# A change to a kernel

A Trainium2 kernel in Tile. Each change is traced through the code before it is run; then its result is given, and at the end why.

## The inputs

From the reference program:

~~~python
D_MODEL = 2048
BATCH = 1
SEQ = 256
DEPTH = 1
DIFF_HEADS = 8
DIFF_D = 64
NSA_HEADS = 8
NSA_KV = 2
NSA_GROUP = NSA_HEADS // NSA_KV
NSA_DK = 128
NSA_DV = 128
CMP_LEN = 32
CMP_STRIDE = 16
CMP_HIDDEN = 256
SLC_LEN = 64
SLC_TOPK = 16
WINDOW = 512
N_BUCKETS = 32
MAX_DISTANCE = 128
D_FF = 5632
CONV_W = 3
Q_BLOCK = 128
EPS = 1e-6
NEG = -1e30
FORCE = 1e30
TINY = 1e-30
DIFF_QK = DIFF_HEADS * 2 * DIFF_D
DIFF_V = DIFF_HEADS * 2 * DIFF_D
NSA_Q = NSA_HEADS * NSA_DK
NSA_K = NSA_KV * NSA_DK
NSA_V = NSA_KV * NSA_DV
N_GATES = NSA_HEADS * 3
SPLIT_SIZES = (DIFF_QK, DIFF_QK, DIFF_V, NSA_Q, NSA_K, NSA_V, NSA_K, NSA_V, NSA_K, NSA_V, N_GATES)
IN_COLS = 2 * DIFF_QK + DIFF_V + NSA_Q + 3 * (NSA_K + NSA_V) + N_GATES
MIX_WIDTH = DIFF_HEADS * 2 * DIFF_D + NSA_HEADS * NSA_DV
ATTN_WIDTH = D_MODEL // 2
HEAD_DIM = 64
N_Q_HEADS = ATTN_WIDTH // HEAD_DIM
N_KV_HEADS = 2
GROUP = N_Q_HEADS // N_KV_HEADS
KV_WIDTH = N_KV_HEADS * HEAD_DIM
WINDOW_2 = 128
BLOCK = 128
def setup_inputs(seed=0):
    out = dict(first_inputs(seed))
    for name, value in second_inputs(seed + 1).items():
        if name != "x":
            out[name + "_2"] = value
    return out
def setup_inputs(seed=0):
    import zlib
    import numpy as np
    out = dict(_drawn_inputs(seed))
    spreads = {}
    factors = {'lambda_q2': 8.0,
     'cmp_pos_k': 8.0,
     'conv_b': 5.884,
     'rnn_lb_logits_2': 8.0,
     'rnn_norm_gain_2': 3.908}
    for name, (base, spread) in spreads.items():
        noise = np.random.default_rng([zlib.crc32(name.encode()), seed]).standard_normal(out[name].shape)
        drawn = base * np.exp(spread * noise) if base else spread * noise
        out[name] = __import__('jax').numpy.asarray(drawn.astype(out[name].dtype))
    for name, factor in factors.items():
        out[name] = (out[name] * factor).astype(out[name].dtype)
    return out
~~~

## The kernel

This version passes the check below. Parts that the changes do not touch are left out, as marked.

~~~python
import math
from collections import deque
from contextlib import ExitStack
import numpy as np
import concourse.bass as bass
import concourse.tile as tile
from concourse import mybir
from concourse._compat import with_exitstack
from concourse.masks import make_identity
F32 = mybir.dt.float32
F32R = mybir.dt.float32r
U8 = mybir.dt.uint8
AF = mybir.ActivationFunctionType
ALU = mybir.AluOpType
AX = mybir.AxisListType
PSUM = bass.MemoryType.PSUM
P = 128
S = 256
D = 2048
KT = D // P
D_FF = 5632
D_FF2 = 8192
NEG = -1e30
# ... lines 24 to 29 stand in the diff
    ("pre_mix", 16), ("pre_ffn", 16), ("mix_pre2", 16), ("mlp_pre2", 16), ("subln", 1),
    ("conv_w", 3 * 88), ("conv_b", 88), ("attn_gain", 8), ("lb", 16), ("rnn_gain", 1),
    ("pos_k", 32), ("pos_v", 32),
):
# ... lines 34 to 37 left out
LEVELS = (64, 32, 16, 8, 4, 2, 1)
@with_exitstack
def tile_two_blocks(ctx, tc, x, xt, w_in, w_out, w_up, w_down, w1k, w2k, w1v, w2v, w_in2, w_out2, w_up2, w_down2,
                    cvec, lamv, tline, post1, post2, post3, post4, sinks, cmask, dist, hmask, vmask, out, dbg=None):
    nc = tc.nc
    V, A, G, T = nc.vector, nc.scalar, nc.gpsimd, nc.tensor
    def dump(name, ap):
        if dbg is not None and name in dbg:
            nc.gpsimd.dma_start(dbg[name], ap)
    con = ctx.enter_context(tc.tile_pool(name="con", bufs=1))
    big = ctx.enter_context(tc.tile_pool(name="big", bufs=1))
    wp = ctx.enter_context(tc.tile_pool(name="wp", bufs=3))
    sm = ctx.enter_context(tc.tile_pool(name="sm", bufs=4))
    acc = ctx.enter_context(tc.tile_pool(name="acc", bufs=4, space=PSUM))
    att = ctx.enter_context(tc.tile_pool(name="att", bufs=4, space=PSUM))
# ... lines 53 to 64 stand in the diff
    def psum_acc():
# ... lines 66 to 71 stand in the diff
        side.extend(steps)
        credit[1] = len(side) / over
    def pump():
        credit[0] = min(credit[0] + credit[1], 4.0)
        while side and credit[0] >= 1.0:
            credit[0] -= 1.0
            side.popleft()()
    def flush():
        while side:
            side.popleft()()
    def skewed(items):
        n = max(len(i) for i in items)
        out = []
        for i in range(len(items) + n - 1):
            for st in range(n):
                j = i - st
                if 0 <= j < len(items) and st < len(items[j]):
# ... lines 89 to 95 stand in the diff
        i0 = 0
        while i0 < len(ks):
            n = 1
            while n < gmax and i0 + n < len(ks) and ks[i0 + n] == ks[i0] + n:
                n += 1
            raw = wp.tile([P, 4 * WMAX], F32, name="raw", tag="raw")
# ... lines 102 to 116 stand in the diff
                    ahead.popleft()()
                kp = {"wh": (wp, "wh"), "wl": (wp, "wl")} if keep is None else {"wh": keep, "wl": keep}
                h, l = [kp[n_][0].tile([P, 2 * WMAX], F32R, name=n_, tag=kp[n_][1]) for n_ in ("wh", "wl")]
                r = raw[:, i * nco:(i + m) * nco]
                A.copy(h[:, :m * nco], r)
                V.tensor_tensor(l[:, :m * nco], r, h[:, :m * nco].bitcast(F32), op=ALU.subtract)
                for j in range(m):
                    yield i0 + i + j, h[:, j * nco:(j + 1) * nco], l[:, j * nco:(j + 1) * nco]
                    if main:
                        pump()
            i0 += n
    def mm_b(ps, xh, xl, kt, h, l, ntile, first, last):
        for j in range(ntile):
# ... lines 130 to 132 left out
            e = last and (j % 2 == 1 or j == ntile - 1)
            T.matmul(o, hj, xh[:, kt, :], start=f, stop=False, skip_group_check=True)
            T.matmul(o, hj, xl[:, kt, :], start=False, stop=False, skip_group_check=True)
            T.matmul(o, lj, xh[:, kt, :], start=False, stop=e, skip_group_check=True)
    def mm_a(ps, ht, lt, h, l, first, last):
        T.matmul(ps, ht, h, start=first, stop=False)
        T.matmul(ps, lt, h, start=False, stop=False)
# ... lines 140 to 152 stand in the diff
        for i, h, l in stream(w, [r[0] for r in rows], c0, nco):
            for t in range(2):
# ... lines 155 to 164 stand in the diff
                    parts = kept[c0] = []
                    for i, h, l in stream(w, [r[0] for r in rows], c0, nco, keep=keep):
                        parts.append((h, l))
                        mm_a(ps, rows[i][1][:, tok(t)], rows[i][2][:, tok(t)], h, l, i == 0, i == n - 1)
                else:
                    for i, (h, l) in enumerate(kept[c0]):
                        mm_a(ps, rows[i][1][:, tok(t)], rows[i][2][:, tok(t)], h, l, i == 0, i == n - 1)
                evac(t, ps, c0, nco)
    def rstd_into(r, ss, n):
        V.tensor_scalar(r, ss, 1.0 / n, EPS, op0=ALU.mult, op1=ALU.add)
        G.tensor_tensor(r, r, nhalf[:, :r.shape[1]], op=ALU.pow)
    def rstd_of(ss, n, width):
# ... lines 177 to 186 stand in the diff
        ss = sm.tile([P, 8], F32, name="ss", tag="ss")
        r = sm.tile([P, 2], F32, name="rc", tag="rc", bufs=2)
        rb = big.tile([P, S], F32, name="rb", tag="rb")
        def chunk(c):
            def f():
                if post is None:
                    for kt in (c * 2, c * 2 + 1):
                        split_evac(xh[:, kt, :], xl[:, kt, :], first[kt // 4][:, kt % 4, :], col(gain, kt))
                else:
                    ys, ry = post
                    for t in range(2):
                        xc = xs[:, t, c * S:(c + 1) * S]
                        V.scalar_tensor_tensor(xc, ys[c // 2][:, t, (c % 2) * S:(c % 2 + 1) * S], ry[t], xc,
                                               op0=ALU.mult, op1=ALU.add)
                    ps = psum_att()
                    for t in range(2):
                        for i in range(2):
                            kt = c * 2 + i
                            T.transpose(ps[:, i * S + t * P:i * S + (t + 1) * P], xs[:, t, kt * P:(kt + 1) * P], ident)
                    for i in range(2):
                        kt = c * 2 + i
# ... lines 208 to 216 stand in the diff
            for t in range(2):
                A.activation(junk[:, :512], xs[:, t, c * 512:(c + 1) * 512], AF.Square, accum_out=ss[:, t * 4 + c:t * 4 + c + 1])
        def rms():
            s2 = sm.tile([P, 2], F32, name="s2", tag="s2")
            V.tensor_reduce(s2, ss.rearrange("p (t c) -> p t c", t=2), axis=AX.X, op=ALU.add)
            rstd_into(r, s2, D)
            ps = psum_att()
            for t in range(2):
                d = sm.tile([P, P], F32, name="rd", tag="rd", bufs=2)
                V.tensor_scalar(d, ones[:, :P], r[:, t:t + 1], None, op0=ALU.mult)
# ... lines 227 to 232 stand in the diff
    def bc(ap, n):
        return ap.unsqueeze(1).to_broadcast([P, n, S])
    def half(ps):
        return ps.rearrange("p (a s) -> p a s", a=2)
    class OutProj:
        def __init__(self, pool, w, gpost):
            self.pool, self.w, self.ys = pool, w, None
            self.grow = []
            for i in range(2):
# ... lines 242 to 248 stand in the diff
            ys, grow = self.ys, self.grow
            if not last:
                for c in range(4):
                    def evac(t, ps, c=c):
                        if first:
                            A.copy(ys[c][:, t, :], ps)
                        else:
                            V.tensor_tensor(ys[c][:, t, :], ps, ys[c][:, t, :], op=ALU.add)
                    block_a(self.w, rows, c * 512, 512, evac)
# ... lines 258 to 271 stand in the diff
                    V.tensor_reduce(s1, ss[t][:, :len(cuts)], axis=AX.X, op=ALU.add)
                    r.append(rstd_of(s1, D, 1)[:, 0:1])
# ... lines 274 to 280 stand in the diff
    with ExitStack() as c1:
        pb = c1.enter_context(tc.tile_pool(name="pb1", bufs=10))
        pm = c1.enter_context(tc.tile_pool(name="pm1", bufs=1))
        pw = c1.enter_context(tc.tile_pool(name="pw1", bufs=3))
        def b4(name):
            return pb.tile([P, 4, S], F32, name=name, tag="b4")
        xf = [b4("xf") for _ in range(4)]
        def load_xt(k, n):
            for g in range(k // 4, (k + n + 3) // 4):
# ... lines 290 to 328 stand in the diff
            T.matmul(ps[:, P:384], q[:, P:S], k, start=True, stop=True)
        def softmax_parts(ps, nT, mn, s, e, i0):
            for t, (o, n, b0) in enumerate(TILES):
                V.tensor_tensor_reduce(e[:, o:o + n], ps[:, o:o + n], nT[:, b0:b0 + n], 1.0, 3.0e38,
                                       ALU.add, ALU.min, mn[:, i0 + t:i0 + t + 1])
            for t, (o, n, _) in enumerate(TILES):
                A.activation(e[:, o:o + n], e[:, o:o + n], AF.Exp, bias=mn[:, i0 + t:i0 + t + 1], scale=-1.0,
                             accum_out=s[:, i0 + t:i0 + t + 1])
        def transposed(e, name):
            pt = psum_att()
            for j in range(3):
                T.transpose(pt[:, j * P:(j + 1) * P], e[:, j * P:(j + 1) * P], ident)
            eT = pw.tile([P, 384], F32, name=name, tag="eT", bufs=4)
            A.copy(eT, pt[:, :384])
            return eT
        def evac_q(dst, scale_b):
# ... lines 345 to 361 stand in the diff
                st["s"] = sm.tile([P, 4], F32, name="s", tag="s")
                st["e"] = []
                ps2 = [psum_att() for _ in range(2)]
                rows = [slice(64 * m, 64 * m + 64) for m in range(2)]
                for m in range(2):
                    T.matmul(ps2[m][:, 0:P], q[rows[m], j, 0:P], k[rows[m], j, 0:P], start=True, stop=True)
                for m in range(2):
                    T.matmul(ps2[m][:, P:384], q[rows[m], j, P:S], k[rows[m], j, :], start=True, stop=True)
                for m in range(2):
                    e = pw.tile([P, 384], F32, name="e", tag=f"e{m}", bufs=2)
                    softmax_parts(ps2[m], tt[:, j, :], st["mn"], st["s"], e, 2 * m)
                    st["e"].append(e)
            def s1():
# ... lines 375 to 379 left out
                V.scalar_tensor_tensor(cf, s[:, 0:2], nlam, rs[:, 2:4], op0=ALU.mult, op1=ALU.mult)
                for t, (o, n, _) in enumerate(TILES):
                    V.scalar_tensor_tensor(es[0][:, o:o + n], es[1][:, o:o + n], cf[:, t:t + 1], es[0][:, o:o + n],
                                           op0=ALU.mult, op1=ALU.add)
                st["aT"] = transposed(es[0], "aT")
            def s2():
                aT, rs = st["aT"], st["rs"]
                po = psum_att()
                vc = slice(j * P, (j + 1) * P)
# ... lines 389 to 392 left out
                for t in range(2):
                    A.activation(junk[:, :P], po[:, tok(t)], AF.Square, scale=rs[:, t:t + 1], accum_out=so[:, t:t + 1])
                r2 = rstd_of(so, 128, 2)
                on = st["on"] = pw.tile([P, S], F32, name="on", tag="on", bufs=2)
# ... lines 397 to 399 left out
            def s3():
                pt = psum_att()
                for t in range(2):
                    T.transpose(pt[:, tok(t)], st["on"][:, tok(t)], ident)
                split_evac(dh, dl, pt[:, :S], sg8)
            return [s0, s1, s2, s3]
        kcT = pm.tile([P, 32], F32, name="kcT")
        vcb = pm.tile([P, 8, P], F32, name="vcb")
        def compress(i, kv, w1, w2, pos):
            bt = pb.tile([P, 32, 2, 16], F32, name="bt", tag="b4")
            G.memset(bt[:, :, :, 15:16], 0.0)
            for g in range(2):
                src = kv[:, 2 * i + g, :]
                win = bass.AP(tensor=src.tensor, offset=src.offset, ap=[list(src.ap[0]), [1, 32], [16, 15]])
                po_ = cv[:, _CV[pos]:_CV[pos] + 32].unsqueeze(2).to_broadcast([P, 32, 15])
                V.tensor_tensor(bt[:, :, g, 0:15], win, po_, op=ALU.add)
            bh = pb.tile([P, 32, 32], F32R, name="bh", tag="b4")
            bl = pb.tile([P, 32, 32], F32R, name="bl", tag="b4")
            btv = bt.rearrange("p l g c -> p l (g c)")
# ... lines 419 to 434 stand in the diff
            def s0():
                pt = psum_att()
                for j in range(2):
                    T.transpose(pt[:, j * 32:(j + 1) * 32], st["hs"][:, j * P:(j + 1) * P], ident[:32, :32])
                st["hT"] = pm.tile([P, 2, 32], F32, name="hT", tag="hT")
                V.tensor_copy(st["hT"], pt[:, :64].rearrange("p (a b) -> p a b", a=2))
            def s1():
                hT = st["hT"]
                po = psum_att()
                if i == 0:
                    for j in range(2):
                        T.matmul(po[:, :32], w2s[:, j, :], hT[:, j, :], start=j == 0, stop=j == 1)
                    V.tensor_copy(kcT, po[:, :32])
                else:
                    hr = pm.tile([P, 2, 2, 4, 16], F32, name="hr")
                    for j in range(2):
                        V.tensor_copy(hr[:, j], hT[:, j, :].rearrange("p (g c) -> p g c", g=2).unsqueeze(2)
                                      .to_broadcast([P, 2, 4, 16]))
                    hrv = hr.rearrange("p j g h c -> p j (g h c)")
                    for g in range(2):
                        for j in range(2):
# ... lines 456 to 462 stand in the diff
            ps = [psum_acc() for _ in range(3)]
            for i, h, l in stream(w_in, range(KT), c0, nco):
                mm_b(ps[:1], xh, xl, i, h, l, 2, i == 0, i == KT - 1)
                for t in range(2):
                    mm_a(ps[1 + t][:, :nco - 256], xh[:, i, tok(t)], xl[:, i, tok(t)], h[:, 256:], l[:, 256:],
                         i == 0, i == KT - 1)
            V.tensor_tensor(t_[:, 0:2, :], half(ps[0]), bc(rb, 2), op=ALU.mult)
            for t in range(2):
                A.mul(t_[:, 2 + t, :], ps[1 + t][:, :256], rc[:, t:t + 1])
                if nco > 512:
                    A.activation(gt[:, t, :], ps[1 + t][:, 256:280], AF.Sigmoid, scale=rc[:, t:t + 1])
            return t_
        pcT = pm.tile([P, 2, S], F32, name="pcT")
        def cmp_scores(nq, g):
            st = {}
            def s0():
                pc = st["pc"] = pm.tile([P, 2, 4, 16], F32, name="pc", tag="pc", bufs=2)
                ps = psum_att()
# ... lines 481 to 484 left out
                for t in range(2):
                    c = pc[:, t]
                    V.scalar_tensor_tensor(c, ps[:, t * 64:(t + 1) * 64].rearrange("p (h c) -> p h c", h=4), -1.0,
                                           cmn[:, t, :].unsqueeze(1).to_broadcast([P, 4, 16]), op0=ALU.mult, op1=ALU.add)
                c = pc.rearrange("p t h c -> p (t h) c")
                mx = sm.tile([P, 8], F32, name="mx", tag="mx")
                V.tensor_reduce(mx, c, axis=AX.X, op=ALU.max)
                V.tensor_tensor(c, c, mx.unsqueeze(2).to_broadcast([P, 8, 16]), op=ALU.subtract)
                A.activation(c, c, AF.Exp)
            def s1():
# ... lines 495 to 510 left out
        def nsa_head(h, nq, tt, branches):
            g, j = h // 4, h % 4
            st = {"e": [], "pT": []}
            def s0():
                for bi, (kvt, _) in enumerate(branches):
                    mn = sm.tile([P, 2], F32, name="mn", tag="mn")
                    s = sm.tile([P, 2], F32, name="s", tag="s")
                    ps = psum_att()
                    scores(ps, nq[:, j, :], kvt[:, g, :])
                    e = pw.tile([P, 384], F32, name="e", tag=f"e{bi}", bufs=2)
                    softmax_parts(ps, tt[:, j, :], mn, s, e, 0)
                    st["e"].append((e, s))
            def s1():
                for (e, s), (_, b) in zip(st["e"], branches):
# ... lines 525 to 528 left out
                    for t, (o, n, _) in enumerate(TILES):
                        V.tensor_scalar(e[:, o:o + n], e[:, o:o + n], rs[:, t:t + 1], None, op0=ALU.mult)
                    st["pT"].append(transposed(e, "pT"))
            def s2():
                po = psum_att()
                T.matmul(po[:, :S], vcb[:64, h, :], pcT[:64, g, :], start=True, stop=False)
                for i, (pT, (kvt, _)) in enumerate(zip(st["pT"], branches)):
                    v = kvt[:, 2:4, g * P:(g + 1) * P]
                    T.matmul(po[:, :S], v[:, 0, :], pT[:, 0:S], start=False, stop=False)
                    T.matmul(po[:, P:S], v[:, 1, :], pT[:, S:384], start=False, stop=i == 1)
                A.copy(mh[:, 4 + h, :], po[:, :S])
# ... lines 540 to 550 stand in the diff
            nq = b4("nq")
            block_b(w_in, 3072 + g * 512, 512, xh, xl, evac_q(nq, rbn))
            if g == 0:
                flush()
            tt = load_T(8 + 4 * g)
# ... lines 556 to 578 stand in the diff
            ah = pa.tile([P, 4, S], F32R, name="ah", tag="ah")
            al = pa.tile([P, 4, S], F32R, name="al", tag="al")
            A.copy(ah, y)
            V.tensor_tensor(al, y, ah.bitcast(F32), op=ALU.subtract)
            act[g] = (ah, al)
            if len(todo) > 1 and g == todo[0][-1] + 1:
                down(todo.pop(0), False)
        return down(todo[0], True)
    with ExitStack() as c2:
        pf = c2.enter_context(tc.tile_pool(name="pf1", bufs=11))
        pa = c2.enter_context(tc.tile_pool(name="pa1", bufs=5))
        op = OutProj(pf, w_down, post2)
        def up(g):
            ab = []
            for u in range(2):
                y = pf.tile([P, 4, S], F32, name="cy", tag="b4")
                def evac(b, ps):
                    z = pf.tile([P, 2, S], F32, name="z", tag="z", bufs=3)
                    V.tensor_tensor(z, half(ps), bc(rb, 2), op=ALU.mult)
                    for i in range(2):
                        j = 2 * b + i
                        ch = u * 44 + g * 4 + j
                        w = [col("conv_w", q_ * 88 + ch) for q_ in range(3)]
                        A.activation(y[:, j, :], z[:, i, :], AF.Identity, bias=col("conv_b", ch), scale=w[2])
                        for q_ in (1, 0):
                            d = 2 - q_
                            V.scalar_tensor_tensor(y[:, j, d:], z[:, i, :S - d], w[q_], y[:, j, d:],
                                                   op0=ALU.mult, op1=ALU.add)
                block_b(w_up, u * D_FF + g * 512, 512, xh, xl, evac)
# ... lines 608 to 613 left out
        xh, xl, rc, rb = to_xT("mix_pre2", res)
    dump("x2", xs)
    with ExitStack() as c3:
        pb = c3.enter_context(tc.tile_pool(name="pb2", bufs=11))
        pm = c3.enter_context(tc.tile_pool(name="pm2", bufs=1))
        pw = c3.enter_context(tc.tile_pool(name="pw2", bufs=2))
        def b4(name):
            return pb.tile([P, 4, S], F32, name=name, tag="b4")
        mh = pm.tile([P, 12, S], F32R, name="mh")
        ml = pm.tile([P, 12, S], F32R, name="ml")
# ... lines 624 to 648 left out
            def f(b, ps):
                V.tensor_tensor(dst[:, 2 * b:2 * b + 2, :], half(ps), bc(sb, 2), op=ALU.mult)
            return f
        def recur(hf, fl, qr):
# ... lines 653 to 670 left out
                def f():
                    E = st[L] = b4("E")
                    bv, ev = runs(bb, L), runs(E, L)
                    ref = bv[:, :, L - 1:L].to_broadcast([P, 4 * S // (2 * L), L])
                    G.tensor_tensor(ev[:, :, L:], bv[:, :, L:], ref, op=ALU.subtract)
                    G.tensor_tensor(ev[:, :, :L], ref, bv[:, :, :L], op=ALU.subtract)
                    A.activation(E, E, AF.Exp)
                    V.tensor_tensor(ev[:, :, L:], ev[:, :, L:], runs(qr, L)[:, :, L:], op=ALU.mult)
                    V.tensor_tensor(ev[:, :, :L], ev[:, :, :L], runs(ky, L)[:, :, :L], op=ALU.mult)
                return f
            def products(L):
                def f():
                    E = st.pop(L)
                    ps = psum_att()
                    if L == P:
                        for j in range(4):
                            T.matmul(ps[:, j * P:(j + 1) * P], E[:, j, 0:P], E[:, j, P:S], start=True, stop=True)
                        A.copy(at[:, 2], ps.rearrange("p (h s) -> p h s", h=4))
                        return
                    for b in range(2):
                        for j in range(4):
                            eb = E[:, j, b * P:(b + 1) * P]
                            up = eb.rearrange("p (n l) -> p n l", l=2 * L)[:, :, L:]
                            T.matmul(ps[:, (b * 4 + j) * 64:(b * 4 + j + 1) * 64], eb, up, start=True, stop=True)
                    dst = at[:, 0:2].rearrange("p b h s -> p (b h) s")
                    src = ps.rearrange("p (m t) -> p m t", m=8)
                    if L == 64:
                        A.copy(dst[:64, :, 64:], src[:64])
                    else:
                        li = LEVELS.index(L) - 1
                        V.copy_predicated(dst.rearrange("p m (n l) -> p m n l", l=2 * L)[:, :, :, L:],
                                          hm[:, li, :].unsqueeze(1).to_broadcast([P, 8, 64])
                                          .rearrange("p m (n l) -> p m n l", l=L),
                                          src.rearrange("p m (n l) -> p m n l", l=L))
                return f
            def diagonal(b):
                def f():
                    ps = psum_att()
                    for j in range(4):
                        T.matmul(ps[:, tok(j)], ky[:, j, tok(b)], qr[:, j, tok(b)], start=True, stop=True)
                    V.copy_predicated(at[:, b], dg.unsqueeze(1).to_broadcast([P, 4, P]), ps.rearrange("p (h s) -> p h s", h=4))
                return f
            lv = (128,) + LEVELS
            steps = [gates, sums, decays(lv[0]), diagonal(0), diagonal(1)]
# ... lines 715 to 720 left out
        def window_heads(hg, qa, kd, va):
# ... lines 722 to 727 left out
            def head(i):
                h = hg * 4 + i
                d = {}
                def s0():
# ... lines 732 to 734 left out
                    rows = slice(64 * (h % 2), 64 * (h % 2) + 64)
# ... lines 736 to 746 left out
                def s1():
# ... lines 748 to 763 left out
            def end():
                mn, s = st["mn"], st["s"]
                es = sm.tile([P, 8], F32, name="es", tag="es")
                V.tensor_tensor(es.rearrange("p (i t) -> p i t", t=2), mn.rearrange("p (i t) -> p i t", t=2),
                                nsk[:, hg * 4:hg * 4 + 4].unsqueeze(2).to_broadcast([P, 4, 2]), op=ALU.subtract)
                A.activation(es, es, AF.Exp)
                V.tensor_tensor(s, s, es, op=ALU.add)
                V.reciprocal(s, s)
                sv = s.rearrange("p (i t) -> p i t", t=2)
                for t in range(2):
                    V.tensor_tensor(ao[t][:, hg * 256:(hg + 1) * 256].rearrange("p (i d) -> p i d", i=4),
                                    st["ex"].rearrange("p i (t d) -> p i t d", t=2)[:, :, t, :],
                                    sv[:, :, t:t + 1].to_broadcast([P, 4, 64]), op=ALU.mult)
            return [head(i) for i in range(4)]
        def window_out():
            def norm():
                so = sm.tile([P, 2], F32, name="so", tag="so")
                sq = sm.tile([P, 2, 2], F32, name="sq", tag="sq")
# ... lines 782 to 789 left out
                def f():
                    pt = psum_att()
                    for t in range(2):
                        T.transpose(pt[:, tok(t)], ao[t][:, j * P:(j + 1) * P], ident)
                    split_evac(mh[:, j, :], ml[:, j, :], pt[:, :S], col("attn_gain", j))
                return f
            return [norm] + [tr(j) for j in range(8)]
        def recur_out(j, at, iv, gv, dh, dl):
            st = {}
            def s0():
# ... lines 800 to 812 left out
            def s1():
# ... lines 814 to 840 left out
        for g in range(2):
            for m in range(2):
                if g == m:
                    A.copy(kd[64 * m:64 * m + 64, g, :], kvt[64 * m:64 * m + 64, 0, :])
# ... lines 845 to 847 left out
        pt = psum_att()
        for t in range(2):
            T.transpose(pt[:, tok(t)], kvt[:, 1, tok(t)], ident)
        A.copy(va, pt[:, :S].rearrange("p (t c) -> p t c", t=2))
        qa = q_block(0)
        side_add(skewed(window_heads(0, qa, kd, va) + window_heads(1, qa, kd, va)), 46)
        fq = f_and_q(1)
        flush()
        ats[1], steps = recur(1, *fq)
        side_add(steps, 46)
        qa = q_block(1)
        iv = [natural(3328, AF.Copy)]
        side_add(skewed(window_heads(2, qa, kd, va) + window_heads(3, qa, kd, va)) + window_out(), 46)
        iv.append(natural(3328 + 512, AF.Copy))
        gv = [natural(4352, AF.Silu)]
        side_add(skewed([recur_out(j, ats[0], iv[0], gv[0], mh[:, 8 + j, :], ml[:, 8 + j, :]) for j in range(4)]), 16)
        gv.append(natural(4352 + 512, AF.Silu))
        flush()
        m2 = big.tile([P, KT, S], F32R, name="m2", tag="xh")
        op = OutProj(pb, w_out2, post3)
        side_add(skewed([recur_out(j, ats[1], iv[1], gv[1], m2[:, j, :], m2[:, 4 + j, :]) for j in range(4)]), 40)
        op.part(rows_of(0, 12, mh, ml))
        flush()
        dump("mh2", mh.bitcast(F32))
        dump("m22", m2[:, :8].bitcast(F32))
# ... lines 873 to 879 stand in the diff
            y = pf.tile([P, 4, S], F32, name="uy", tag="b4")
            def evac(b, ps):
                V.scalar_tensor_tensor(y[:, 2 * b:2 * b + 2, :], half(ps), 0.0, bc(rb, 2), op0=ALU.max, op1=ALU.mult)
# ... lines 883 to 894 stand in the diff
    large = 16 + (np.log(nf / np.float32(16)) / np.float32(math.log(8.0)) * np.float32(16)).astype(np.int32)
    return np.where(n < 16, n, np.minimum(large, 31))
def _lay_out(inp):
    g = {k: np.ascontiguousarray(v) for k, v in inp.items()}
    f = np.float32
    cols = []
    def add(a):
        cols.append(np.ascontiguousarray(a, dtype=f))
    def tiles(v):
        return v.reshape(-1, P).T
    add(tiles(g["pre_mix_norm"][0]))
    add(tiles(g["pre_ffn_norm"][0]))
    add(tiles(g["mix_pre_gain_2"][0]))
    add(tiles(g["mlp_pre_gain_2"][0]))
    add(tiles(g["diff_subln"][0]))
    for j in range(3):
        add(tiles(g["conv_w"][0, j]))
    add(tiles(g["conv_b"][0]))
    add(tiles(g["attn_out_gain_2"][0]))
    for j in range(2):
        add(tiles(g["rnn_lb_logits_2"][j]))
    add(tiles(g["rnn_norm_gain_2"][0]))
    add(g["cmp_pos_k"][0].T)
    add(g["cmp_pos_v"][0].T)
    cvec = np.concatenate(cols, axis=1)
    lamv = np.stack([g["lambda_q1"][0], g["lambda_q2"][0], g["lambda_k1"][0], g["lambda_k2"][0]]).reshape(1, 256)
    delta = 128 + np.arange(P)[:, None] - np.arange(S)[None]
    tline = np.concatenate([g["rel_bias"], np.full((1, 16), NEG, f)], axis=0)[np.where(delta >= 0, _bucket(delta), 32)].transpose(2, 0, 1)
    q = np.arange(S)
    c = np.arange(16)
    cm = ((16 * c[None] + 31 <= q[:, None]) & (c[None] < 15)).astype(f)
    cmask = cm.reshape(2, P, 16).transpose(1, 0, 2)
# ... lines 927 to 931 left out
    vmask = (np.arange(P)[:, None] // 16 == np.arange(8)[None]).astype(f)
# ... lines 933 to 940 left out
def kernel(**inputs):
# ... lines 942 to 947 left out
    for i, a in enumerate(_lay_out(inputs)):
        arrays[f"in_{i}_dram"] = a
        args.append(nc.dram_tensor(f"in_{i}_dram", a.shape, _mybir.dt.from_np(a.dtype), kind="ExternalInput").ap())
    args.append(nc.dram_tensor("out_0_dram", (S, D), F32, kind="ExternalOutput").ap())
# ... lines 952 to 955 left out
~~~

## The check

Each version is built for the chip and then run in the instruction-level simulator with its race detector on. The run must end, and the outputs must be finite and agree with the reference within bounds. A version can fail by a data race, a semaphore race, a deadlock, NaN or inf, wrong values, a read of memory that it has not written, or a refusal by the build. The simulator fills memory that was never written with NaN and refuses most reads of bytes that still belong to an earlier tile. Tile gives a tile its slot at its first write; tiles of one tag take their slots in the order in which the code first writes them, while other ready work may be reordered; a deadlock over slots is found when the kernel is built.

## Change 1, to the kernel above

~~~diff
--- before.py
+++ after.py
@@ -24,6 +24,10 @@
 TINY = 1e-30
 EPS = 1e-6
 WMAX = 512
+WARM = 8
+NR = 4
+APART = 2
+APART2 = 3
 _CV = {}
 _n = 0
 for _name, _w in (
@@ -53,12 +57,13 @@
     cv = con.tile([P, NCV], F32, name="cv")
     xs = big.tile([P, 2, D], F32, name="xs")
     nc.sync.dma_start(cv[:, :KT], cvec[:, :KT])
+    ones = con.tile([P, S], F32, name="ones")
+    V.memset(ones, 1.0)
     ident = con.tile([P, P], F32, name="ident")
     make_identity(nc, ident)
     nhalf = con.tile([P, 16], F32, name="nhalf")
     G.memset(nhalf, -0.5)
-    ones = con.tile([P, S], F32, name="ones")
-    G.memset(ones, 1.0)
+    junk = con.tile([P, 512], F32, name="junk")
     def col(name, i=0):
         o = _CV[name] + i
         return cv[:, o:o + 1]
@@ -66,6 +71,10 @@
         return acc.tile([P, 512], F32, name="pacc", tag="acc")
     def psum_att():
         return att.tile([P, 512], F32, name="patt", tag="att")
+    A.copy(junk[:, :S], ones)
+    warm = psum_att()
+    for _ in range(WARM):
+        T.matmul(warm[:, :S], ones[:, :P], ones, start=True, stop=True)
     side = deque()
     credit = [0.0, 0.0]
     def side_add(steps, over):
@@ -89,7 +98,7 @@
                     out.append(items[j][st])
         return out
     ahead = deque()
-    early = deque()
+    loads = deque()
     def stream(w, ks, c0, nco, main=True, keep=None):
         gmax = min(8, 4 * WMAX // nco)
         pmax = min(4, 2 * WMAX // nco)
@@ -102,15 +111,12 @@
             rv = raw[:, :n * nco].rearrange("p (k c) -> p k c", k=n)
             r0 = ks[i0] * P
             src = w[r0:r0 + n * P, c0:c0 + nco].rearrange("(k p) c -> p k c", p=P)
-            if len(early) == 5:
-                nc.sync.dma_start(rv[:, :2], src[:, :2])
-                early.popleft()()
-                nc.sync.dma_start(rv[:, 2:], src[:, 2:])
-                early.popleft()()
-            else:
-                nc.sync.dma_start(rv, src)
-            if early:
-                early.popleft()()
+            cut = loads.popleft() if loads else [n]
+            for a in cut:
+                if callable(a):
+                    a()
+                else:
+                    nc.sync.dma_start(rv[:, a[0]:a[1]] if a != n else rv, src[:, a[0]:a[1]] if a != n else src)
             for i in range(0, n, pmax):
                 m = min(pmax, n - i)
                 if main and ahead:
@@ -140,13 +146,19 @@
         T.matmul(ps, ht, l, start=False, stop=last)
     def tok(t):
         return slice(t * P, (t + 1) * P)
-    def block_b(w, c0, nco, xh, xl, evac):
+    def block_b(w, c0, nco, xh, xl, evac, before=None):
         nt = nco // P
         ps = [psum_acc() for _ in range((nt + 1) // 2)]
         for i, h, l in stream(w, range(KT), c0, nco):
             mm_b(ps, xh, xl, i, h, l, nt, i == 0, i == KT - 1)
-        for b, p in enumerate(ps):
-            evac(b, p)
+        def end():
+            for b, p in enumerate(ps):
+                evac(b, p)
+        if before == "wait":
+            return end
+        if before:
+            before()
+        end()
     def block_a(w, rows, c0, nco, evac):
         ps = [psum_acc()[:, :nco] for _ in range(2)]
         n = len(rows)
@@ -155,10 +167,12 @@
                 mm_a(ps[t], rows[i][1][:, tok(t)], rows[i][2][:, tok(t)], h, l, i == 0, i == n - 1)
         for t in range(2):
             evac(t, ps[t])
-    def blocks_apart(w, rows, cuts, evac, keep):
+    def blocks_apart(w, rows, cuts, evac, keep, between=None):
         n = len(rows)
         kept = {}
         for t in range(2):
+            if t == 1 and between:
+                between()
             for c0, nco in cuts:
                 ps = (psum_acc if t == 0 else psum_att)()[:, :nco]
                 if t == 0:
@@ -177,10 +191,17 @@
         r = sm.tile([P, 16], F32, name="rstd", tag="rstd")
         rstd_into(r[:, :width], ss, n)
         return r
-    junk = con.tile([P, 512], F32, name="junk")
     def split_evac(dh, dl, ps, g):
         A.mul(dh, ps, g)
         V.scalar_tensor_tensor(dl, ps, g, dh.bitcast(F32), op0=ALU.mult, op1=ALU.subtract)
+    def load_x(c):
+        cs = slice(c * 512, (c + 1) * 512)
+        nc.sync.dma_start(xs[:, :, cs], x[:, cs].rearrange("(t p) c -> p t c", p=P))
+    def both(*steps):
+        def f():
+            for step in steps:
+                step()
+        return f
     def to_xT(gain, post=None, first=None):
         xh = big.tile([P, KT, S], F32R, name="xh", tag="xh")
         xl = big.tile([P, KT, S], F32R, name="xl", tag="xl")
@@ -208,9 +229,8 @@
                         split_evac(xh[:, kt, :], xl[:, kt, :], ps[:, i * S:(i + 1) * S], col(gain, kt))
                 if c % 2 == 1 and c > 1 and post is not None:
                     squares(c // 2 - 1)
-                if c == 7:
-                    for c_ in range(4) if post is None else (3,):
-                        squares(c_)
+                if c == 7 and post is not None:
+                    squares(3)
                     rms()
             return f
         def squares(c):
@@ -227,6 +247,10 @@
                 T.transpose(ps[:, t * P:(t + 1) * P], d, ident)
             A.copy(rb, ps[:, :S])
         ahead.extend([chunk(c) for c in range(8)])
+        if post is None:
+            ld = [lambda c=c: load_x(c) for c in range(4)]
+            sq = [lambda c=c: squares(c) for c in range(4)]
+            ahead.extend([both(), ld[0], ld[1], ld[2], both(ld[3], sq[0]), sq[1], sq[2], both(sq[3], rms)])
         for _ in range(1 if post is None else 2):
             ahead.popleft()()
         return xh, xl, r, rb
@@ -242,7 +266,7 @@
                 g = pool.tile([P, 1024], F32, name="grow", tag="b4")
                 nc.gpsimd.dma_start(g, gpost[:, i * 1024:(i + 1) * 1024].to_broadcast([P, 1024]))
                 self.grow.append(g)
-        def part(self, rows, last=False, apart=2):
+        def part(self, rows, last=False, done=None):
             first = self.ys is None
             if first:
                 self.ys = [self.pool.tile([P, 2, 512], F32, name="y", tag="b4") for _ in range(4)]
@@ -258,14 +282,15 @@
                 return None
             ss = [sm.tile([P, 8], F32, name="ssy", tag=f"ssy{t}", bufs=2) for t in range(2)]
             r = []
-            done = [0, 0]
+            apart = APART if done is None else APART2
+            n_done = [0, 0]
             cuts = [(0, 512), (512, 512), (1024, 512), (1536, 256), (1792, 256)]
             late = cuts[-apart:]
             def evac(t, ps, c0, n):
                 y = ys[c0 // 512][:, t, c0 % 512:c0 % 512 + n]
                 V.tensor_tensor(y, ps, y, op=ALU.add)
-                i = done[t]
-                done[t] += 1
+                i = n_done[t]
+                n_done[t] += 1
                 A.activation(junk[:, :n], y, AF.Square, accum_out=ss[t][:, i:i + 1])
                 if i == len(cuts) - 1:
                     s1 = sm.tile([P, 1], F32, name="s1", tag="s1")
@@ -274,7 +299,9 @@
                 V.tensor_tensor(y, y, grow[c0 // 1024][:, c0 % 1024:c0 % 1024 + n], op=ALU.mult)
             for c0, n in cuts[:-apart]:
                 block_a(self.w, rows, c0, n, lambda t, ps: evac(t, ps, c0, n))
-            blocks_apart(self.w, rows, late, evac, (self.pool, "b4"))
+            blocks_apart(self.w, rows, late, evac, (self.pool, "b4"), done and (lambda: done(0, ys, r[0])))
+            if done:
+                done(1, ys, r[1])
             return ys, r
     def rows_of(k0, n, h, l, j0=0):
         return [(k0 + i, h[:, j0 + i, :], l[:, j0 + i, :]) for i in range(n)]
@@ -290,39 +317,44 @@
                 a, b = max(k, 4 * g), min(k + n, 4 * g + 4)
                 nc.sync.dma_start(xf[g][:, a - 4 * g:b - 4 * g, :], xt[a * P:b * P, :].rearrange("(k p) s -> p k s", p=P))
         load_xt(0, 2)
-        early.extend([lambda: load_xt(2, 2), lambda: nc.sync.dma_start(cv[:, KT:], cvec[:, KT:]),
-                      lambda: load_xt(4, 4), lambda: load_xt(8, 8),
-                      lambda: nc.sync.dma_start(xs, x.rearrange("(t p) c -> p t c", p=P))])
+        loads.extend([
+            [(0, 1), (1, 2), lambda: load_xt(2, 2), (2, 4), lambda: load_xt(4, 4)],
+            [(0, 4), lambda: load_xt(8, 4)],
+            [(0, 4), lambda: load_xt(12, 4)],
+        ])
         xh, xl, rc, rb = to_xT("pre_mix", first=xf)
         mh = pm.tile([P, 12, S], F32R, name="mh")
         ml = pm.tile([P, 12, S], F32R, name="ml")
         cm = pm.tile([P, 2, 16], F32, name="cm")
-        nc.gpsimd.dma_start(cm, cmask)
         cmn = pm.tile([P, 2, 16], F32, name="cmn")
-        V.tensor_scalar(cmn, cm, -NEG, NEG, op0=ALU.mult, op1=ALU.add)
         vm = pm.tile([P, 8], F32, name="vm")
-        nc.gpsimd.dma_start(vm, vmask)
         rbd = pm.tile([P, S], F32, name="rbd")
         rbn = pm.tile([P, S], F32, name="rbn")
+        def consts():
+            nc.sync.dma_start(cv[:, KT:], cvec[:, KT:])
+            nc.sync.dma_start(cm, cmask)
+            nc.sync.dma_start(vm, vmask)
+            nc.sync.dma_start(lv, lamv.to_broadcast([P, 256]).rearrange("p (a b) -> p a b", a=4))
         def scales():
             V.tensor_scalar(rbd, rb, -0.125, None, op0=ALU.mult)
             V.tensor_scalar(rbn, rb, -(128 ** -0.5), None, op0=ALU.mult)
+        def others():
             V.tensor_scalar(sg8, col("subln"), 0.8, None, op0=ALU.mult)
-        ahead.append(scales)
+            V.tensor_scalar(cmn, cm, -NEG, NEG, op0=ALU.mult, op1=ALU.add)
+            V.tensor_tensor(lp, lv[:, 0:2, :], lv[:, 2:4, :], op=ALU.mult)
+            V.tensor_reduce(ls, lp, axis=AX.X, op=ALU.add)
+            A.activation(ls, ls, AF.Exp)
+            V.scalar_tensor_tensor(nlam, ls[:, 1:2], -0.2, ls[:, 0:1], op0=ALU.add, op1=ALU.subtract)
+        ahead.extend([both(scales, consts), others])
         def load_T(h0):
             t_ = pm.tile([P, 4, S], F32, name="tt", tag="tt", bufs=2)
-            nc.gpsimd.dma_start(t_, tline[h0:h0 + 4].rearrange("h p s -> p h s"))
-            V.tensor_scalar(t_, t_, -1.0, None, op0=ALU.mult)
+            nc.sync.dma_start(t_, tline[h0:h0 + 4].rearrange("h p s -> p h s"))
+            G.tensor_scalar(t_, t_, -1.0, 1.0, op0=ALU.mult, op1=ALU.mult)
             return t_
         lv = pm.tile([P, 4, 64], F32, name="lv")
-        nc.gpsimd.dma_start(lv, lamv.to_broadcast([P, 256]).rearrange("p (a b) -> p a b", a=4))
         lp = pm.tile([P, 2, 64], F32, name="lp")
-        V.tensor_tensor(lp, lv[:, 0:2, :], lv[:, 2:4, :], op=ALU.mult)
         ls = pm.tile([P, 2], F32, name="ls")
-        V.tensor_reduce(ls, lp, axis=AX.X, op=ALU.add)
-        A.activation(ls, ls, AF.Exp)
         nlam = pm.tile([P, 1], F32, name="nlam")
-        V.scalar_tensor_tensor(nlam, ls[:, 1:2], -0.2, ls[:, 0:1], op0=ALU.add, op1=ALU.subtract)
         sg8 = pm.tile([P, 1], F32, name="sg8")
         def scores(ps, q, k):
             T.matmul(ps[:, 0:P], q[:, 0:P], k[:, 0:P], start=True, stop=True)
@@ -345,17 +377,18 @@
             def f(b, ps):
                 V.tensor_tensor(dst[:, 2 * b:2 * b + 2, :], half(ps), bc(scale_b, 2), op=ALU.mult)
             return f
-        def diff_block(i):
+        def diff_block(i, before=None):
             q, k = b4("dq"), b4("dk")
-            block_b(w_in, i * 512, 512, xh, xl, evac_q(q, rbd))
+            block_b(w_in, i * 512, 512, xh, xl, evac_q(q, rbd), before)
+            tt = load_T(4 * i)
             block_b(w_in, 1024 + i * 512, 512, xh, xl, evac_q(k, rb))
             v = pb.tile([P, 2, 512], F32, name="dv", tag="b4")
             def evac(t, ps):
                 A.mul(v[:, t, :], ps, rc[:, t:t + 1])
             block_a(w_in, rows_of(0, KT, xh, xl), 2048 + i * 512, 512, evac)
-            return q, k, v
-        def diff_head(j, qkv, tt, dh, dl):
-            q, k, v = qkv
+            return q, k, v, tt
+        def diff_head(j, qkv, dh, dl):
+            q, k, v, tt = qkv
             st = {}
             def s0():
                 st["mn"] = sm.tile([P, 4], F32, name="mn", tag="mn")
@@ -419,16 +452,17 @@
             A.copy(bh, btv)
             V.tensor_tensor(bl, btv, bh.bitcast(F32), op=ALU.subtract)
             w2s = pm.tile([P, 2, P], F32, name="w2s", tag="w2s", bufs=2)
-            nc.gpsimd.dma_start(w2s, w2.rearrange("(k p) c -> p k c", p=P))
+            nc.sync.dma_start(w2s, w2.rearrange("(k p) c -> p k c", p=P))
             st = {}
-            def rows8(c):
+            def rows(c):
                 def f():
                     if c == 0:
                         st["hid"] = psum_att()[:32, :256]
-                    for i_, h, l in stream(w1, range(8 * c, 8 * c + 8), 0, 256, False):
-                        l_ = 8 * c + i_
+                        st["w"] = stream(w1, range(32), 0, 256, False)
+                    for _ in range(NR):
+                        l_, h, l = next(st["w"])
                         mm_a(st["hid"], bh[:, l_, :], bl[:, l_, :], h, l, l_ == 0, l_ == 31)
-                    if c == 3:
+                    if c == 32 // NR - 1:
                         hs = st["hs"] = pm.tile([32, 256], F32, name="hs", tag="hs")
                         A.activation(hs, st["hid"], AF.Gelu_apprx_tanh)
                 return f
@@ -456,7 +490,7 @@
                             T.matmul(po[:64, tok(g)], hrv[:, j, g * 64:(g + 1) * 64], w2s[:, j, :], start=j == 0, stop=j == 1)
                     for h in range(8):
                         A.mul(vcb[:64, h, :], po[:64, tok(h // 4)], vm[:64, h % 4:h % 4 + 1])
-            return [rows8(c) for c in range(4)] + [s0, s1]
+            return [rows(c) for c in range(32 // NR)] + [s0, s1]
         gt = pm.tile([P, 2, 24], F32, name="gt")
         def kv_block(c0, nco):
             t_ = b4("kv")
@@ -540,11 +574,12 @@
                 V.tensor_tensor(ml[:, 4 + h, :], po[:, :S], mh[:, 4 + h, :].bitcast(F32), op=ALU.subtract)
             return [s0, s1, s2]
         kv = b4("kcvc")
-        block_b(w_in, 4096, 512, xh, xl, evac_q(kv, rb))
-        side_add(compress(0, kv, w1k, w2k, "pos_k") + compress(1, kv, w1v, w2v, "pos_v"), 76)
-        tt = load_T(0)
-        qkv = diff_block(0)
-        side_add(skewed([diff_head(j, qkv, tt, mh[:, j, :], ml[:, j, :]) for j in range(4)]), 44)
+        kv_evac = block_b(w_in, 4096, 512, xh, xl, evac_q(kv, rb), "wait")
+        def kv_done():
+            kv_evac()
+            side_add(compress(0, kv, w1k, w2k, "pos_k") + compress(1, kv, w1v, w2v, "pos_v"), 60)
+        qkv = diff_block(0, kv_done)
+        side_add(skewed([diff_head(j, qkv, mh[:, j, :], ml[:, j, :]) for j in range(4)]), 44)
         kw = kv_block(5120, 536)
         ks = kv_block(4608, 512)
         for g in range(2):
@@ -556,23 +591,22 @@
             side_add(cmp_scores(nq, g) + skewed([nsa_head(4 * g + j, nq, tt, ((kw, 2), (ks, 1))) for j in range(4)]), 60 if g == 0 else 46)
         qkv = diff_block(1)
         flush()
-        tt = load_T(4)
         m2 = big.tile([P, KT, S], F32R, name="m2", tag="xh")
         op = OutProj(pb, w_out, post1)
-        side_add(skewed([diff_head(j, qkv, tt, m2[:, j, :], m2[:, 4 + j, :]) for j in range(4)]), 44)
+        side_add(skewed([diff_head(j, qkv, m2[:, j, :], m2[:, 4 + j, :]) for j in range(4)]), 44)
         op.part(rows_of(0, 4, mh, ml) + rows_of(8, 8, mh, ml, 4))
         flush()
         dump("mh", mh.bitcast(F32))
         dump("m2", m2[:, :8].bitcast(F32))
         xh, xl, rc, rb = to_xT("pre_ffn", op.part(rows_of(4, 4, m2, m2[:, 4:]), True))
     dump("x1", xs)
-    def feed_forward(pool, pa, op, groups, up, parts):
+    def feed_forward(pool, pa, op, groups, up, parts, done=None):
         act = {}
         def down(gs, last):
             rows = []
             for g in gs:
                 rows += rows_of(4 * g, 4, *act.pop(g))
-            return op.part(rows, last)
+            return op.part(rows, last, done if last else None)
         todo = list(parts)
         for g in range(groups):
             y = up(g)
@@ -873,7 +907,7 @@
         xh, xl, rc, rb = to_xT("mlp_pre2", op.part(rows_of(12, 4, m2, m2[:, 4:]), True))
     dump("x3", xs)
     with ExitStack() as c4:
-        pf = c4.enter_context(tc.tile_pool(name="pf2", bufs=11))
+        pf = c4.enter_context(tc.tile_pool(name="pf2", bufs=15))
         pa = c4.enter_context(tc.tile_pool(name="pa2", bufs=5))
         op = OutProj(pf, w_down2, post4)
         def up(g):
@@ -883,12 +917,16 @@
             block_b(w_up2, g * 512, 512, xh, xl, evac)
             A.activation(y, y, AF.Square)
             return y
-        ys, r = feed_forward(pf, pa, op, 16, up, ((0, 1, 2, 3), (4, 5, 6, 7), (8, 9, 10, 11), (12, 13, 14), (15,)))
-        for t in range(2):
+        def done(t, ys, r):
             for c in range(4):
                 xc = xs[:, t, c * 512:(c + 1) * 512]
-                V.scalar_tensor_tensor(xc, ys[c][:, t, :], r[t], xc, op0=ALU.mult, op1=ALU.add)
+                if t == 0:
+                    G.tensor_scalar(ys[c][:, t, :], ys[c][:, t, :], r, 1.0, op0=ALU.mult, op1=ALU.mult)
+                    G.tensor_tensor(xc, ys[c][:, t, :], xc, op=ALU.add)
+                else:
+                    V.scalar_tensor_tensor(xc, ys[c][:, t, :], r, xc, op0=ALU.mult, op1=ALU.add)
                 nc.sync.dma_start(out[tok(t), c * 512:(c + 1) * 512], xc)
+        feed_forward(pf, pa, op, 16, up, ((0, 1, 2, 3), (4, 5, 6, 7), (8, 9, 10, 11), (12, 13, 14), (15,)), done)
 def _bucket(delta):
     n = np.maximum(delta, 0)
     nf = np.maximum(n, 1).astype(np.float32)
~~~

### Trace

1. The diff, in order.
   - Constants `WARM`, `NR`, `APART`, `APART2`.
   - `ones` is filled on VectorE; `junk` moves up.
   - A warm-up `A.copy` into `junk` and eight matmuls into an `att` bank.
   - `early` becomes `loads`, a list of cuts per raw tile.
   - `block_b` gains `before`; `blocks_apart` gains `between`.
   - New helpers `load_x` and `both`; the squares and `rms` of the first `to_xT` go into `ahead`.
   - `part` takes `done`, and late cuts come from `APART`/`APART2`.
   - Constant loads move to `consts`/`others` on SP; `load_T` moves to SP plus GpSimd and into `diff_block`.
   - `compress` holds one generator over eight steps.
   - `kcvc` is evacuated late.
   - `pf2` goes from 11 to 15 slots, and the final output half t=0 moves to GpSimd.

2. Warm-up: `V.memset(ones, 1.0)` precedes `A.copy(junk[:, :S], ones)` and `T.matmul(warm[:, :S], ones[:, :P], ones, start=True, stop=True)`. `ones` is [128, 256], so the output is 256 fp32 columns of one bank. `psum_att` is defined above the call. Nothing reads `warm`; its slot is released after the eighth matmul. No unwritten byte is read.

3. `loads`: the first stream is `block_b(w_in, 4096, 512, ...)`. gmax = min(8, 2048//512) = 4, pmax = 2, so there are four raw tiles with n = 4. Trip 0 loads rows (0,1), (1,2), xt 2..3, rows (2,4), xt 4..7; all four rows are covered. Trips 1 and 2 load (0,4) plus xt 8..11 and 12..15. Trip 3 finds `loads` empty, so `cut = [4]`, `a == n`, a whole copy. Every later stream, compress included, takes `[n]`.

4. Does each chunk find its `xf` and precede its matmul? Chunk 0 runs inside `to_xT`, after `load_xt(0, 2)`. Each trip pops twice: trip 0 runs chunks 1 (kt 2,3) and 2 (kt 4,5), both issued loads above them; trip 1 runs 3 and 4 (kt 8,9, loaded in trip 1); trip 2 runs 5 and 6 (kt 12,13, loaded in trip 2); trip 3 runs 7 and the empty `both()`. A matmul on kt 4g needs chunk 2g, popped in the previous trip. Closed. The gain columns are `cv[:, :KT]`, loaded at the top.

5. Is `rb` written before its readers? Stream 2 is the q block of `diff_block(0, kv_done)`, with eight pops: ld0, ld1, ld2, ld3+sq0, sq1, sq2, sq3+rms, scales+consts. `squares(c)` follows `load_x(c)` each time. `rms` writes `rc` and `rb`, `scales` writes `rbd` and `rbn`. Only after that `before()` runs `kv_evac` (reads `rb`) and then `end()` (reads `rbd`). Outside `rms`, `rc` is first read in the v block, later.

6. Constants: `cv[:, KT:]` is written by `consts` in pop 8; `compress`, called in `kv_done`, reads `pos_k` after that. `vm` is loaded there too. `others` is the first pop of stream 3, before any pump there, and writes `sg8`, `cmn`, `nlam` from `lv`, already issued. Their readers are side steps added later. The names `lv`, `lp`, `ls`, `sg8` are bound before the closures run.

7. PSUM: the delayed `kcvc` block keeps two `acc` banks while the q block takes two; bufs=4. `end()` of kv is written before q's, and the k block comes afterwards. There is no cycle.

8. `b4` in block 1 has 10 slots: xf 4, kv 5, bt/bh/bl of the first compress 6 to 8, bt and bh of the second 9 and 10, bl 11 takes an `xf` slot; the last reader of any `xf` tile was chunk 7. dq takes another. Afterwards four bh/bl, dq, dk, dv make seven live. Closed.

9. `compress` generator: nco = 256, gmax 8, pmax 4, so each of the 8 steps consumes exactly one wh/wl pair, and a raw spans two steps. Could the held raw starve `wp` (3 slots)? Rate is 20/60, one step per three pumps; a main raw starts every four. At most the held raw, the current main raw and one more are live, and the main raw's readers do not depend on the held one. `hid` is one `att` bank of four, started at l_ = 0 and stopped at l_ = 31, steps 0 to 7. All 32 rows are taken.

10. `load_T(4)` now precedes the flush: tag `tt` has two slots, order tt0, tt8, tt12, tt4. tt12 takes tt0, whose readers are all written by the end of the flush at g == 0. tt4 needs tt8 released, which is sure if head 3's `s0` of g = 0 is written earlier. That step is number C+7, where C is the step count of `cmp_scores` (its return stands among omitted lines). For C = 2: 14/60 × 16 pumps gives 3 steps; then 11+14 = 25 over 46, another 16 pumps give 9. Twelve steps against nine needed. C = 3 gives 13 against 10; C = 4 about 14 against 11. The slot is freed by earlier code; no deadlock.

11. `G.tensor_scalar(t_, t_, -1.0, 1.0, ...)` touches SBUF only. The Trainium skill's GPSIMD page bars that engine from PSUM; neither this operand nor those in `done` lie there. The loads moved to SP involve no cast: `lamv`, `tline`, `cmask` and `vmask` are in fp32, and weights already pass through SP into F32.

12. Final `part`: `APART2 = 3` gives late cuts 512, 256, 256. The last part has four rows: cut 512 keeps two pairs (4 tiles), each 256 cut one pair (2), so 8. With ys 4 and grow 2 that is 14 of 15 `b4` slots, and the last `uy` fits as well. Other calls keep APART 2, thus 4 tiles, as their pools held before.

13. `r[0]` at `between`: t = 0 reaches `n_done` 5 in the t = 0 loop, so `r` has one entry before `done(0, ys, r[0])`, and the `grow` multiply of that last cut is issued inside `evac`. `r[1]` exists before `done(1, ...)`. GpSimd scales `ys[c][:, 0, :]`, adds to `xs`, and the DMA follows. Tile tracks these dependencies; the t = 1 evacuations write other columns of the same tiles. All eight output pieces are stored.

14. Space: `pf2` 15 × 4096 = 61440 plus `pa2` 10 × 4096 = 40960 is 102400. Common pools: con 5.7K, big 50176, wp 49152, sm roughly 3K, total near 210.5K bytes against about 208 KiB. This is close, and sm has omitted tags. The first scope bounds it: pb1 40960, printed pm1 tiles 48576, pw1 14336, together 103872, over the same common pools. The old kernel already fitted that, 1472 bytes more than the new fourth scope. Closed.

15. Weighing: no fault was followed to a failure. The riskiest new access is tt4's write before the flush, closed by the pump count, 12 steps done against 9 needed; next is the `pf2` growth, closed by comparison with block 1. The forecast is that the version builds, runs and agrees with the reference.

Verdict before the run: it passes the check (chance of passing: 88 in 100).

### Result

The version passed the check.

## Why change 1 passed

A near version read memory that it had not written, or went out of bounds:

~~~text
RuntimeError: Attempt to read data for sbuf tensor xf_106 (id: 13) accessed memory that's uninitialized
~~~

From that version to this one:

~~~diff
--- before.py
+++ after.py
@@ -319,7 +319,7 @@
         load_xt(0, 2)
         loads.extend([
-            [(0, 1), (1, 2), lambda: load_xt(2, 2), (2, 4)],
-            [lambda: load_xt(4, 4), (0, 4)],
-            [lambda: load_xt(8, 4), (0, 4), lambda: load_xt(12, 4)],
+            [(0, 1), (1, 2), lambda: load_xt(2, 2), (2, 4), lambda: load_xt(4, 4)],
+            [(0, 4), lambda: load_xt(8, 4)],
+            [(0, 4), lambda: load_xt(12, 4)],
         ])
         xh, xl, rc, rb = to_xT("pre_mix", first=xf)
@@ -922,5 +922,5 @@
                 xc = xs[:, t, c * 512:(c + 1) * 512]
                 if t == 0:
-                    A.mul(ys[c][:, t, :], ys[c][:, t, :], r)
+                    G.tensor_scalar(ys[c][:, t, :], ys[c][:, t, :], r, 1.0, op0=ALU.mult, op1=ALU.mult)
                     G.tensor_tensor(xc, ys[c][:, t, :], xc, op=ALU.add)
                 else:
~~~

The most fragile place is the first stream, where `loads` and `ahead` must stay in step. With nco 512 each raw holds four k-tiles and `pmax` is 2, so each trip issues its cut list and then pops two entries of `ahead`.

Chunk 0 runs inside `to_xT`. Trip 0 pops chunks 1 (kt 2, 3) and 2 (kt 4, 5); trip 1 pops 3 and 4 (kt 6 to 9); trip 2 pops 5 and 6 (kt 10 to 13). Chunk 2 therefore already needs `xf[1]` in trip 0. The list `[(0, 1), (1, 2), lambda: load_xt(2, 2), (2, 4), lambda: load_xt(4, 4)]` writes it there. `[(0, 4), lambda: load_xt(8, 4)]` writes kt 8 to 11 before chunk 4 in the same way, and `load_xt(12, 4)` comes before chunk 6.

The near version kept `load_xt(4, 4)` for trip 1 and `load_xt(8, 4)` for trip 2. Chunks 2 and 4 then read `xf[1]` and `xf[2]` before the code writes them. The message says `xf_106` was uninitialized; the tile is likely `xf[1]`, read by chunk 2, the first of the two.

The rule is the check's, shown by the message: for most reads, those of `split_evac` here among them, a tile must be written, in code order, before it is read. Tile can order a read only behind a write already traced.

On a chip. No chip run of this version is shown, and a pass in the simulator leaves that open.

The trace in hindsight. The forecast was right, and step 4 decided it: it ran the pops by hand and placed each `load_xt` ahead of its chunk.

Step 9 is false in "one step per three pumps; a main raw starts every four" for the second compress. The k and v blocks give 32 pumps, so about 10 of 20 steps run at 20/60. Adding 16 `diff_head` steps makes 26 over 44, about 0.59 per pump, and `kv_block(5120, 536)` starts a raw every three pumps. The held raw is freed sooner, so the conclusion stands.

Step 10 is false in its counts, which step 15 repeats. `pump` adds credit even when `side` is empty, and neither `flush` nor `side_add` resets it. The 26 steps end within the 48 pumps before the `flush` at g == 0, which finds `side` empty, and about 3 of credit carries over. For `C` = 2 the two blocks then run 6 and 8 steps, 14 against 9 needed, so the margin is wider and the conclusion stands.

Step 10 assumed the length `C` of `cmp_scores`, and step 14 an `sm` total with omitted tags. The pass settles that `tt` does not deadlock and `pf2` fits.

To carry over. When loads are attached to the trips of one queue and their consumers are popped from another, count the pops per trip and check that each load is issued before the first pop that reads its tile, including the last pop of the same trip.
